# A change to a kernel

A Trainium2 kernel in Tile. Each change is traced through the code before it is run; then its result is given, and at the end why.

## The inputs

From the reference program:

~~~python
D_MODEL = 1024
BATCH = 1
SEQ = 256
DEPTH = 2
HEAD_DIM = 64
ATTN_BLOCK = 128
DIL_PATTERNS = ((128, 1), (512, 4), (2048, 16))
N_DIL = 3
DIL_HEADS = 6
CONV_WIDTH = 384
CONV_K = 3
NSA_Q_HEADS = 6
NSA_KV_HEADS = 2
NSA_GROUP = NSA_Q_HEADS // NSA_KV_HEADS
CMP_BLOCK = 32
CMP_STRIDE = 16
CMP_HIDDEN = 128
SEL_BLOCK = 64
N_SEL = 16
NSA_WINDOW = 512
N_NSA_BRANCH = 3
SWA_Q_HEADS = 6
SWA_KV_HEADS = 2
SWA_GROUP = SWA_Q_HEADS // SWA_KV_HEADS
SWA_WINDOW = 128
BRANCH_WIDTH = 384
N_BRANCH = 4
D_FF = 2816
N_EXPERTS = 8
TOP_K = 2
D_FF_EXPERT = 3584
PLE_DIM = 256
LN_EPS = 1e-5
ALPHA = (2 * DEPTH) ** 0.25
BETA = (8 * DEPTH) ** -0.25
NEG_INF = -1e30
DIL_WIDTH = N_DIL * DIL_HEADS * HEAD_DIM
NSA_KV_WIDTH = NSA_KV_HEADS * HEAD_DIM
SWA_KV_WIDTH = SWA_KV_HEADS * HEAD_DIM
N_IN = sum(COLUMN_SIZES)
kernel_name = 'hybrid_dilated_conv_nsa_swa_moe_deepnorm'
~~~

The reference program's inputs, by name, type and shape:

~~~text
x: float32 [1, 256, 1024]
p: float32 [2, 1, 256, 256]
w_in: float32 [2, 1024, 6418]
conv_w: float32 [2, 3, 384]
cmp_pos: float32 [2, 2, 32, 64]
cmp_w1: float32 [2, 2, 2048, 128]
cmp_b1: float32 [2, 2, 128]
cmp_w2: float32 [2, 2, 128, 64]
cmp_b2: float32 [2, 2, 64]
sinks: float32 [2, 6]
w_branch: float32 [2, 4, 384, 1024]
w_merge_gate: float32 [2, 4, 1024, 1024]
b_merge_gate: float32 [2, 4, 1024]
w_out: float32 [2, 1024, 1024]
ln_mix_g: float32 [2, 1024]
ln_mix_b: float32 [2, 1024]
ffn_w_gate: float32 [1, 1024, 2816]
ffn_w_up: float32 [1, 1024, 2816]
ffn_w_down: float32 [1, 2816, 1024]
w_router: float32 [1, 1024, 8]
b_router: float32 [1, 8]
moe_w_gate: float32 [1, 8, 1024, 3584]
moe_w_up: float32 [1, 8, 1024, 3584]
moe_w_down: float32 [1, 8, 3584, 1024]
ple_w: float32 [2, 256, 1024]
ple_gate_w: float32 [2, 1024, 1024]
ple_gate_b: float32 [2, 1024]
ln_ffn_g: float32 [2, 1024]
ln_ffn_b: float32 [2, 1024]
~~~

## The kernel

This version passes the check below. Parts that the changes do not touch are left out, as marked.

~~~python
from contextlib import ExitStack
import concourse.bass as bass
import concourse.tile as tile
from concourse import mybir
from concourse.masks import make_identity
F32 = mybir.dt.float32
F32R = mybir.dt.float32r
BF16 = mybir.dt.bfloat16
I32 = mybir.dt.int32
AF = mybir.ActivationFunctionType
ALU = mybir.AluOpType
AX = mybir.AxisListType
PSUM = bass.MemoryType.PSUM
P = 128
S = 256
NT = S // P
D = 1024
KD = D // P
DEPTH = 2
NF = 2816 // P
NE = 8
NBIG = 2
HP = P // 2
FE = 3584
NFB = FE // 512
NVC = 260
NV = 6 * NVC
WCOL = 4 * NVC
ALPHA = (2 * DEPTH) ** 0.25
EPS = 1e-5
BIG = 1e30
GELU_C = 0.7978845608028654
PP_CONV, PP_POS, PP_B1, PP_B2K, PP_BM, PP_N = 0, 9, 41, 43, 44, 76
Z_CMP, Z_QC, Z_KD, Z_CONV = 18, 22, 25, 29
RW_GM, RW_BM, RW_GF, RW_BF, RW_PB, RW_V2, RW_SK, RW_N = 0, 1024, 2048, 3072, 4096, 5120, 5184, 5190
def build(ctx, tc, d):
    nc = tc.nc
    v, sc, te, gp = nc.vector, nc.scalar, nc.tensor, nc.gpsimd
    sb = ctx.enter_context(tc.tile_pool(name="sb", bufs=1))
    dram = ctx.enter_context(tc.tile_pool(name="dram", bufs=1, space=bass.MemoryType.DRAM))
    NRAW, NWS, NGT, NZA = 3, 4, 16, 16
    def stile(shape, dt, tag, bufs=1, pool=sb):
        return pool.tile(shape, dt, tag=tag, name=tag, bufs=bufs)
# ... lines 44 to 50 left out
    def raw_half():
        if not spare:
            pair = stile([P, 2, WCOL], F32, "raw", NRAW)
            spare.extend((pair[:, 0], pair[:, 1]))
        return spare.pop(0)
    def raw_pair():
        spare.clear()
        return stile([P, 2, WCOL], F32, "raw", NRAW).rearrange("p a n -> p (a n)")
    def load(src, cols):
        raw = raw_half()
        nc.sync.dma_start(raw[:, :cols], src)
        return raw
    def split_into(hi, lo, src):
        return sc.copy(hi, src), v.tensor_tensor(lo, src, hi.bitcast(F32), ALU.subtract)
    def wsplit(src, cols):
        raw = load(src, cols)
        hi = stile([P, WCOL], F32R, "wh", NWS)
        lo = stile([P, WCOL], F32R, "wl", NWS)
        split_into(hi[:, :cols], lo[:, :cols], raw[:, :cols])
        return hi, lo
    def mm3(*jobs):
        late = []
        for ps, (ah, al), (bh, bl), asl, bsl, first, last, stream in jobs:
            te.matmul(ps, ah[asl], bh[bsl], start=first, stop=False)
            if stream == "a":
                te.matmul(ps, ah[asl], bl[bsl], start=False, stop=False)
                late.append((ps, al[asl], bh[bsl], last))
            else:
                te.matmul(ps, al[asl], bh[bsl], start=False, stop=False)
                late.append((ps, ah[asl], bl[bsl], last))
        for ps, lhs, rhs, last in late:
            te.matmul(ps, lhs, rhs, start=False, stop=last)
    def cs(c0, n):
        return (slice(None), slice(c0, c0 + n))
    def tok_proj(pss, n, wsrc, act, lag, keep=0):
        ws, kept = {}, []
        for k0 in range(n + lag):
            for t in range(NT):
                k = k0 - t * lag
                if not 0 <= k < n:
                    continue
                if k not in ws:
                    ws[k] = wsplit(wsrc(k), 1024)
                def step(k=k, t=t):
                    a, sl = act(k, t)
                    mm3(*[(pss[t][:, c * 512:(c + 1) * 512], a, ws[k], sl, cs(c * 512, 512), k == 0, k == n - 1, "b")
                          for c in range(2)])
                if t == NT - 1 and k >= n - keep:
                    kept.append(step)
                else:
                    step()
        return kept
    def feature_jobs(ps, w):
        return [(ps[:, :S], w, (xt_h, xt_l), cs(k * P, P), (slice(None), slice(None), k), k == 0, k == KD - 1, "a")
                for k in range(KD)]
    def rows_tile(i, off, n, tag="row", bufs=2):
        t = stile([P, n], F32, tag, bufs)
        nc.sync.dma_start(t, d["rows"][i:i + 1, off:off + n].broadcast_to([P, n]))
        return t
    xt_h = stile([P, NT, KD, P], F32R, "xth")
    xt_l = stile([P, NT, KD, P], F32R, "xtl")
# ... lines 112 to 128 left out
    def to_xt(bank, x, t):
        def half(q):
            ps = bank()
            for c in range(4):
                k = 4 * q + c
                te.transpose(ps[:, c * P:(c + 1) * P], x[:, k * P:(k + 1) * P], ident)
            split_into(xt_h[:, t, 4 * q:4 * q + 4, :], xt_l[:, t, 4 * q:4 * q + 4, :],
                       ps.rearrange("p (c n) -> p c n", c=4))
        return half
    with tc.tile_pool(name="psa", bufs=1, space=PSUM) as pa:
        def mm_ps():
            return pa.tile([P, 512], F32, tag="mm", name="mm", bufs=3)
        def po_ps():
            return pa.tile([P, 512], F32, tag="po", name="po", bufs=1)
        def sc_ps():
            return pa.tile([P, 1024], F32, tag="sc", name="sc", bufs=2)
        raw = raw_half()
        w0 = tuple(stile([P, WCOL], F32R, n, NWS) for n in ("wh", "wl"))
        for q in range(2):
            xr = stile([P, 4, S], F32, "x", 4)
            for a in range(0, 4, 2):
# ... lines 150 to 152 left out
                nc.sync.dma_start(raw[c], d["wz"][0, 0][c])
                split_into(*(z.rearrange("p t k n -> p k t n")[:, k:k + 2] for z in (xt_h, xt_l)),
                           xr[:, a:a + 2, :].rearrange("p k (t n) -> p k t n", t=NT))
                split_into(w0[0][c], w0[1][c], raw[c])
        pw_dram = dram.tile([NT, 2, P, 512], F32, name="pw_dram", tag="pw_dram")
        for i in range(DEPTH):
            with tc.tile_pool(name=f"mix{i}", bufs=1) as mp:
                def zmm(f):
                    w = w0 if i + f == 0 else wsplit(d["wz"][i, f], 1024)
                    ps = mm_ps()
                    mm3(*feature_jobs(ps, w))
                    return ps
                def ztile(f, scale=None, tag="za", bufs=NZA, off=0, width=S):
                    ps = zmm(f)
                    z = stile([P, width], F32, tag, bufs, mp)
                    if scale is None:
                        v.tensor_copy(z[:, off:off + S], ps[:, :S])
                    else:
                        sc.mul(z[:, off:off + S], ps[:, :S], scale)
                    return z
                NSC = -0.125
                za = {}
                def z_a(j):
                    for g in range(3):
                        za["q", g, j] = ztile(6 * j + 2 * g, NSC)
                        za["k", g, j] = ztile(6 * j + 2 * g + 1)
                vt = stile([P, NT, NV], F32, "vt", 1, mp)
                def z_v():
                    for c in range(6):
                        pst = [mm_ps() for _ in range(NT)]
                        w = [wsplit(d["wv"][i, 2 * c + half], WCOL) for half in range(2)]
                        for t in range(NT):
                            for half in range(2):
                                mm3(*[(pst[t][:, :NVC], (xt_h, xt_l), w[half],
                                       (slice(None), t, 4 * half + kk),
                                       cs(kk * NVC, NVC), half + kk == 0, half == 1 and kk == 3, "b")
                                      for kk in range(4)])
                        for t in range(NT):
                            (sc.copy if t else v.tensor_copy)(vt[:, t, c * NVC:(c + 1) * NVC], pst[t][:, :NVC])
                def branch_out(ps, hi, lo, scale):
                    sc.mul(hi, ps, scale)
                    v.scalar_tensor_tensor(lo, ps, scale, hi.bitcast(F32), ALU.mult, ALU.subtract)
                def new_branch():
                    return [(stile([P, S], F32R, "brh", 12, mp), stile([P, S], F32R, "brl", 12, mp)) for _ in range(3)]
                def soft_tile():
                    return stile([P, 3 * S], F32, "ms", 2, mp)
                def pt_tile():
                    return stile([P, 3 * S], F32, "pt", 2, mp)
                def sm(n):
                    return stile([P, n], F32, f"sm{n}", 6, mp)
                def softmax_rows(pe, st, spans):
                    n = len(spans)
                    for b, (o, w) in enumerate(spans):
                        sc.activation(pe[:, o:o + w], pe[:, o:o + w], AF.Exp, bias=st[:, b:b + 1], scale=-1.0,
                                      accum_out=st[:, n + b:n + b + 1])
                    v.reciprocal(st[:, 2 * n:3 * n], st[:, n:2 * n])
                def scale_rows(pe, f, spans):
                    for b, (o, w) in enumerate(spans):
                        v.tensor_scalar(pe[:, o:o + w], pe[:, o:o + w], f[:, b:b + 1], None, ALU.mult)
                def transposed(pe, nb):
                    pst = sc_ps()
                    for b in range(nb):
                        te.transpose(pst[:, b * P:(b + 1) * P], pe[:, b * P:(b + 1) * P], ident)
                    return pst
                def half(s):
                    return slice(64 * s, 64 * s + 64)
                def together(products, behind=False):
                    for n, (out, lhs, rhs, first, last) in enumerate(products):
                        ins = te.matmul(out, lhs, rhs, start=first, stop=last)
                        if n or behind:
                            tc.keep_in_program_order(ins)
                def pv(po, t, blocks):
                    todo = [blocks(s) for s in range(2)]
                    together([(po[half(s), t * P:(t + 1) * P], *todo[s][n], n == 0, n == len(todo[s]) - 1)
                              for n in range(len(todo[0])) for s in (1, 0)])
                def attn_a(j, br):
                    po = po_ps()
                    for t in range(NT):
                        nk = (t + 1) * P
                        n = 3 * nk
                        mask = (ma0 if t == 0 else ma1).rearrange("p g n -> p (g n)")
                        groups = ((0, 1),) if t == 0 else ((0,), (1,))
                        tiles = [sc_ps() for _ in groups]
                        pss = [tiles[0][:, 512 * s:] if t == 0 else tiles[s] for s in range(2)]
                        together([(pss[s][:, g * nk:(g + 1) * nk], za["q", g, j][half(s), t * P:(t + 1) * P],
                                   za["k", g, j][half(s), :nk], True, True) for g in range(3) for s in range(2)], t > 0)
                        where = {}
                        for heads in groups:
# ... lines 241 to 249 left out
                            pst = transposed(pe, 3 * nh * (t + 1))
                            pt = pt_tile()
                            sc.copy(pt[:, :nh * n], pst[:, :nh * n])
                            for b, s in enumerate(heads):
                                where[s] = pt[:, b * n:b * n + n]
                        def blocks(s):
                            return [(vt[:, kb, (g * 6 + 2 * j + s) * 64:(g * 6 + 2 * j + s) * 64 + 64],
                                     where[s][:, g * nk + kb * P:g * nk + (kb + 1) * P])
                                    for g in range(3) for kb in range(t + 1)]
                        pv(po, t, blocks)
                    branch_out(po[:, :S], br[j][0], br[j][1], 0.5)
                def attn_d(br, zq, zk):
                    for j in range(3):
                        po = po_ps()
                        tiles = [sc_ps() for _ in range(NT)]
                        together([(tiles[t][:, 512 * s:512 * s + (t + 1) * P], zq[j][half(s), t * P:(t + 1) * P],
                                   zk[half(s), :(t + 1) * P], True, True) for t in range(NT) for s in range(2)], j > 0)
                        pe = soft_tile()
                        st = sm(12)
                        es = sm(4)
                        spans = [(0, P), (P, P), (2 * P, S), (2 * P + S, S)]
                        for b, (o, w) in enumerate(spans):
                            t, s = divmod(b, 2)
                            h = 3 * s + j
                            v.tensor_tensor_reduce(pe[:, o:o + w], tiles[t][:, 512 * s:512 * s + w],
                                                   ma0[:, 0, :] if t == 0 else md1, 1.0, nsk[:, h:h + 1], ALU.add,
                                                   ALU.min, st[:, b:b + 1])
                            sc.activation(pe[:, o:o + w], pe[:, o:o + w], AF.Exp, bias=st[:, b:b + 1], scale=-1.0,
# ... lines 278 to 285 left out
                        pst = transposed(pe, 6)
                        pt = pt_tile()
                        sc.copy(pt, pst[:, :3 * S])
                        for t in range(NT):
                            pv(po, t, lambda s: [
                                (vt[:, kb, 1408 + s * 64:1408 + s * 64 + 64],
                                 pt[:, spans[2 * t + s][0] + kb * P:spans[2 * t + s][0] + (kb + 1) * P])
                                for kb in range(t + 1)])
                        branch_out(po[:, :S], br[j][0], br[j][1], 0.5)
                def compress():
                    gall = stile([P, 2, 16, 2, 16], F32, "row", 2)
                    gs = [gall[:, kv] for kv in range(2)]
                    for kv in range(2):
# ... lines 299 to 301 left out
                        for hd in range(2):
                            r = slice(64 * hd, 64 * hd + 64)
                            v.tensor_copy(f[0:64, hd, 0:256], ps[r, 0:256])
                            sc.copy(f[64:128, hd, 0:255], ps[r, 1:256])
# ... lines 306 to 323 left out
                    for kv in range(2):
                        c = slice(kv * 32, kv * 32 + 32)
                        v.tensor_scalar(hx[:, c], ps[:, kv * 64:kv * 64 + 32], pp[:, PP_B1 + kv:PP_B1 + kv + 1], None,
                                        ALU.add)
# ... lines 328 to 348 left out
                def nsa_gates():
                    gt = stile([P, NT, 3, 6], F32, "gtok", 1, mp)
                    flat = gt.rearrange("p t b h -> p t (b h)")
                    sc.activation(flat, vt[:, :, 1536:1554], AF.Tanh, scale=0.5)
                    v.tensor_scalar(flat, flat, 1.0, None, ALU.add)
                    v.tensor_scalar(gt[:, 0, 0, :], gt[:, 0, 0, :], vis, None, ALU.mult)
                    return gt
                def attn_c(br, zq, zs, zw, vc, gt):
# ... lines 357 to 359 left out
                    for j in range(3):
                        po = po_ps()
                        for t in range(NT):
                            nk = (t + 1) * P
                            mask = ma0[:, 0, :] if t == 0 else mc1
                            groups = ((0, 1),) if t == 0 else ((0,), (1,))
                            tiles = [sc_ps() for _ in groups]
                            pss = [tiles[0][:, 512 * s:] if t == 0 else tiles[s] for s in range(2)]
                            wo = 16 + nk if t == 0 else 512
                            together([(pss[s][:, o:o + w], zq[j][half(s), t * P:(t + 1) * P], z[half(s), :w], True, True)
                                      for z, o, w in ((zw, wo, nk), (zs, 0, 16 + nk)) for s in range(2)],
                                     j + t > 0)
                            where = {}
                            pc = pcs[(j + t) % 2]
                            for heads in groups:
# ... lines 375 to 399 left out
                                for b, s in enumerate(heads):
                                    te.transpose(pst[:, 512 + b * P:512 + (b + 1) * P], pc[:, s], ident)
                                pt = pt_tile()
                                sc.copy(pt[:, :512 + nh * P], pst[:, :512 + nh * P])
                                for b, s in enumerate(heads):
                                    where[s] = (pt[:, 2 * nk * b:2 * nk * (b + 1)], pt[:, 512 + b * P:512 + (b + 1) * P])
                            def blocks(s):
                                return [(vt[:, kb, 1152 + br_i * 128 + s * 64:1152 + br_i * 128 + s * 64 + 64],
                                         where[s][0][:, br_i * nk + kb * P:br_i * nk + (kb + 1) * P])
                                        for br_i in range(2) for kb in range(t + 1)] + [(vc[:, s], where[s][1])]
# ... lines 410 to 427 left out
                def gates(m):
                    gs = []
                    for j in range(KD):
                        w = wsplit(d["wmg"][i, m, j], 1024)
                        ps = mm_ps()
                        mm3(*feature_jobs(ps, w))
                        g = stile([P, S], F32, "gt", NGT, mp)
                        sc.activation(g, ps[:, :S], AF.Tanh, bias=bmh[:, m * 8 + j:m * 8 + j + 1], scale=0.5)
                        gs.append(g)
                    return gs
                def merge(m, br, gs, first, last):
                    for jp in range(4):
                        w = wsplit(d["wbr"][i, m, jp], 768)
                        for j2 in range(2):
                            j = 2 * jp + j2
                            ps = mm_ps()
                            mm3(*[(ps[:, :S], w, br[k], cs((j2 * 3 + k) * P, P), cs(0, S), k == 0, k == 2, "a")
                                  for k in range(3)])
                            dst = merged[j] if first else gs[j]
                            v.scalar_tensor_tensor(dst, gs[j], 1.0, ps[:, :S], ALU.add, ALU.mult)
                            if not first:
                                gp.tensor_tensor(merged[j], merged[j], gs[j], ALU.add)
                            if last:
                                hi = stile([P, S], F32R, "za", NZA, mp)
                                lo = stile([P, S], F32R, "za", NZA, mp)
                                split_into(hi, lo, merged[j])
                                m_split[j] = (hi, lo)
                br_a, br_b = new_branch(), new_branch()
# ... lines 456 to 466 left out
                def keep(ap, n, base, step, cm, fill=BIG):
                    gp.affine_select(ap, ap, pattern=[[step, n]], compare_op=ALU.is_ge, fill=fill, base=base,
                                     channel_multiplier=cm)
# ... lines 470 to 532 left out
                praw = stile([P, 2, S], F32, "ms", 2, mp)
                nc.sync.dma_start(praw, d["pt"][i])
                wp = stile([P, 3, WCOL], F32R, "vt", 1, mp)
                pe_h, pe_l = [], []
# ... lines 537 to 553 left out
                                        ALU.subtract)
                pso = [sc_ps() for _ in range(NT)]
                tok_proj(pso, KD, lambda k: d["wo"][i, k], lambda k, t: (m_split[k], cs(t * P, P)), 2)
                for t in range(NT):
                    for c in range(2):
                        ps = mm_ps()
                        ts, cc = cs(t * P, P), slice(c * 512, c * 512 + 512)
                        for k in range(2):
                            te.matmul(ps, pe_h[k][ts], wp[:, k, cc], start=(k == 0), stop=False)
                            te.matmul(ps, pe_l[k][ts], wp[:, k, cc], start=False, stop=False)
                        te.matmul(ps, pe_h[0][ts], wp[:, 2, cc], start=False, stop=False)
                        for n in range(2):
                            te.matmul(ps[:, n * S:(n + 1) * S], pe_h[1][ts], wl1[2 * c + n], start=False, stop=(n == 1))
                        for n in range(2):
                            o = stile([P, S], F32, "gt", NGT, mp)
                            sc.copy(o, ps[:, n * S:(n + 1) * S])
                            sc.dma_start(pw_dram[t, c][:, n * S:(n + 1) * S], o)
            with tc.tile_pool(name=f"chan{i}", bufs=1) as mp:
                x_new = []
                for t in range(NT):
                    xn = stile([P, D], F32, "x", 4)
                    def fill(c):
                        cc = cs(c * 512, 512)
                        v.scalar_tensor_tensor(xn[cc], x_tok[t][cc], ALPHA, pso[t][cc], ALU.mult, ALU.add)
                    layer_norm(xn, *rows, fill, to_xt(po_ps if t else mm_ps, xn, t))
                    x_new.append(xn)
                x_tok = x_new
                if i % 2 == 1:
                    route = moe_route(tc, d, stile, mm_ps, x_tok, xt_h, xt_l, split_into, mm3, ident, ones_bf)
                    moe_start, moe_run = moe(tc, d, mp, stile, route, split_into, raw_pair, (NRAW, NWS), ident)
                    moe_start(mm_ps)
                psg = [sc_ps() for _ in range(NT)]
                kept = tok_proj(psg, KD, lambda k: d["wpg"][i, k],
                                lambda k, t: ((xt_h, xt_l), (slice(None), t, k)), 2, 4 if i % 2 else 0)
                res, pb = [], []
                def embed(t):
                    if t == 0:
                        pb.append(rows_tile(i, RW_PB, D))
                    pw = [stile([P, 512], F32, "hl" if c else "hh", 2, mp) for c in range(2)]
                    for c in range(2):
                        nc.sync.dma_start(pw[c], pw_dram[t, c])
                    u = stile([P, D], F32, "x", 4)
                    v.tensor_tensor(u, psg[t], pb[0], ALU.add)
                    sc.activation(u, u, AF.Tanh, scale=0.5)
                    for c in range(2):
                        cc = cs(c * 512, 512)
                        v.scalar_tensor_tensor(u[cc], u[cc], 1.0, pw[c], ALU.add, ALU.mult)
                    if i % 2 == 0:
                        v.scalar_tensor_tensor(u, x_tok[t], ALPHA, u, ALU.mult, ALU.add)
                    res.append(u)
                for t in range(NT):
                    if kept:
                        kept.append(lambda t=t: embed(t))
                    else:
                        embed(t)
                if i % 2 == 0:
                    j = i // 2
                    psd = [sc_ps() for _ in range(NT)]
                    LAG = 4
                    def gate_up(f):
                        pair = []
                        for nm in ("fg", "fu"):
                            w = wsplit(d[nm][j, f], 1024)
                            ps = mm_ps()
                            mm3(*feature_jobs(ps, w))
                            pair.append(ps)
                        hs = stile([P, S], F32, "hs", 2, mp)
                        sc.activation(hs, pair[0][:, :S], AF.Silu)
                        v.tensor_tensor(hs, hs, pair[1][:, :S], ALU.mult)
                        hi = stile([P, S], F32R, "fh", LAG + 3, mp)
                        lo = stile([P, S], F32R, "fl", LAG + 3, mp)
                        split_into(hi, lo, hs)
                        return hi, lo
                    hs, wd = {}, {}
                    def down(f, t):
                        if not 0 <= f < NF:
                            return
                        if t == 0:
                            raw = load(d["fd"][j, f], 1024)
                            wd[f] = [stile([P, D], F32R, n, LAG + 2, mp) for n in ("dh", "dl")]
                            split_into(*wd[f], raw[:, :D])
                        mm3(*[(psd[t][:, c * 512:(c + 1) * 512], hs[f], wd[f], cs(t * P, P), cs(c * 512, 512),
                               f == 0, f == NF - 1, "b") for c in range(2)])
# ... lines 637 to 644 left out
                    for t in range(NT):
                        xn = res[t]
                        def fill(c):
                            cc = cs(c * 512, 512)
                            v.tensor_tensor(xn[cc], xn[cc], psd[t][cc], ALU.add)
                        layer_norm(xn, *rows, fill, to_xt(po_ps if t else mm_ps, xn, t))
                        x_new.append(xn)
                    x_tok = x_new
                else:
                    rows = []
                    moe_run((mm_ps, po_ps, sc_ps), kept, res, lambda:
                            rows.extend(rows_tile(i, o, D) for o in (RW_GF, RW_BF)), lambda t: v.scalar_tensor_tensor(res[t], x_tok[t], ALPHA, res[t], ALU.mult, ALU.add))
                    for t in range(NT):
                        xn = res[t]
                        layer_norm(xn, *rows, lambda c: None, lambda c: nc.sync.dma_start(
                            d["out"][t * P:(t + 1) * P, c * 512:(c + 1) * 512], xn[:, c * 512:(c + 1) * 512]))
def moe_route(tc, d, stile, mm_ps, x_tok, xt_h, xt_l, split_into, mm3, ident, ones_bf):
    nc = tc.nc
    v, sc, te, gp = nc.vector, nc.scalar, nc.tensor, nc.gpsimd
# ... lines 664 to 666 left out
    slots = [stile([P, P], F32, f"slots{n}") for n in range(2)]
    gp.iota(slots[0], pattern=[[1, P]], base=0, channel_multiplier=0, allow_small_or_imprecise_dtypes=True)
    gp.iota(slots[1].rearrange("p (h n) -> p h n", h=2), pattern=[[0, 2], [1, HP]], base=0, channel_multiplier=0,
            allow_small_or_imprecise_dtypes=True)
    wr = stile([P, KD * NE], F32, "wr")
# ... lines 672 to 675 left out
    wrl = stile([P, KD * NE], F32R, "wrl")
    split_into(wrh, wrl, wr)
    ps = mm_ps()
    mm3(*[(ps[:NE, :S], (wrh, wrl), (xt_h, xt_l), (slice(None), slice(k * NE, k * NE + NE)), (slice(None), slice(None), k),
           k == 0, k == KD - 1, "a") for k in range(KD)])
    lt = stile([NE, S], F32, "lt")
    v.tensor_scalar(lt, ps[:NE, :S], br, None, ALU.add)
    ps = mm_ps()
# ... lines 684 to 720 left out
    ps = mm_ps()
# ... lines 722 to 742 left out
    v.tensor_reduce(pos, hot, AX.X, ALU.add)
    over = stile([P, NE], F32, "over")
    cap = stile([P, NE], F32, "cap")
    v.tensor_scalar(cap, pos, float(NBIG), float(P - HP), ALU.is_lt, ALU.mult)
    v.tensor_scalar(cap, cap, float(HP), None, ALU.add)
    v.tensor_tensor(over, cnt, cap, ALU.subtract)
    most = stile([P, 1], F32, "cmax")
    v.tensor_reduce(most, over, AX.X, ALU.max)
    v.tensor_scalar(most, most, 0.0, None, ALU.max)
    cmi = stile([P, 1], I32, "cmi")
    v.tensor_copy(cmi, most)
    hot = stile(sq, F32, "hot")
    v.tensor_tensor(hot, pos.unsqueeze(1).broadcast_to(sq), eidx.unsqueeze(2).broadcast_to(sq), ALU.is_equal)
    prod = stile(sq, F32, "hprod", 2)
    v.tensor_tensor(prod, hot, eidx.unsqueeze(1).broadcast_to(sq), ALU.mult)
    order = stile([P, NE], F32, "order")
    v.tensor_reduce(order, prod, AX.X, ALU.add)
    orderi = stile([P, NE], I32, "orderi")
    v.tensor_copy(orderi, order)
    srank = stile(sh, F32, "srank")
    scomb = stile(sh, F32, "scomb")
    for dst, src in ((srank, rank), (scomb, comb)):
        for t in range(NT):
            prod = stile(sq, F32, "hprod", 2)
            v.tensor_tensor(prod, hot, src[:, t].unsqueeze(1).broadcast_to(sq), ALU.mult)
            v.tensor_reduce(dst[:, t], prod, AX.X, ALU.add)
    return dict(comb=comb, rank=rank, cap=cap, cmi=cmi, x=x_tok, slots=slots, idx=idx, order=orderi, srank=srank,
                scomb=scomb)
def moe(tc, d, mp, stile, r, split_into, raw_pair, bufs, ident):
    nc = tc.nc
    v, sc, te, gp = nc.vector, nc.scalar, nc.tensor, nc.gpsimd
    slots, x = r["slots"], r["x"]
    NRAW, NWS = bufs
    NMR = 8
    count = [0]
    def pair(src):
        n = count[0]
        count[0] += 1
        raw = stile([P, 2 * D], F32, "mraw", NMR, mp) if n % (NMR + NRAW) < NMR else raw_pair()[:, :2 * D]
        nc.sync.dma_start(raw, src)
        return raw[:, :D], raw[:, D:]
    def wsplit(raw):
        hi, lo = (stile([P, WCOL], F32R, x, NWS) for x in ("wh", "wl"))
        last[:] = split_into(hi[:, :D], lo[:, :D], raw)
        return hi, lo
    last = []
    def cols(c0, n):
        return (slice(None), slice(c0, c0 + n))
    mm, tr = te.matmul, te.transpose
    def mm3(jobs):
        late = []
        for ps, (ah, al), (bh, bl), asl, bsl, first, last_ in jobs:
            mm(ps, ah[asl], bh[bsl], start=first, stop=False)
            mm(ps, al[asl], bh[bsl], start=False, stop=False)
            late.append((ps, ah[asl], bl[bsl], last_))
        for ps, lhs, rhs, last_ in late:
            mm(ps, lhs, rhs, start=False, stop=last_)
    class Big:
        def __init__(self, bank, src, rk, wcol):
            self.src, self.wcol, self.bank = src, wcol, bank
            self.pm = stile([P, NT, P], F32, "pm", 2, mp)
            for t in range(NT):
                v.tensor_scalar(self.pm[:, t], slots[0], rk(t), None, ALU.is_equal)
            self.eh, self.el = (stile([P, KD, P], F32R, x) for x in ("xth", "xtl"))
            self.steps = [lambda q=q: self.gather(q) for q in range(4)] + [self.scatter_matrix]
        def gather(self, q):
            ps = self.bank()
            for k in range(2 * q, 2 * q + 2):
                for t in range(NT):
                    mm(ps[cols((k % 2) * P, P)], x[t][cols(k * P, P)], self.pm[:, t], start=(t == 0), stop=(t == NT - 1))
            split_into(self.eh[:, 2 * q:2 * q + 2], self.el[:, 2 * q:2 * q + 2],
                       ps[:, :2 * P].rearrange("p (c n) -> p c n", c=2))
        def scatter_matrix(self):
            self.pt = stile([P, S], F32R, "pt", 2, mp)
            ps = self.bank()
            for t in range(NT):
                tr(ps[cols(t * P, P)], self.pm[:, t], ident)
            sc.copy(self.pt, ps[:, :S])
        def gate_up(self, pb, f, between):
            pg, pu = pb.gu(), pb.gu()
            for kk in range(4):
                for raw, ps in zip(pair(self.src("mgu", f * 4 + kk)), (pg, pu)):
                    w = wsplit(raw)
                    mm3([(ps, (self.eh, self.el), w, (slice(None), 2 * kk + a), cols(a * 512, 512),
                          kk + a == 0, kk == 3 and a == 1) for a in range(2)])
                    between()
            return pg, pu
        def activate(self, gu, behind_split=True):
            pg, pu = gu
            h = stile([P, 512], F32, "h", 2, mp)
            with ExitStack() as behind:
                if last and behind_split:
                    behind.enter_context(tc.issue_after(last[0].ins))
                    behind.enter_context(tc.issue_after(last[1].ins))
                sc.activation(h, pg, AF.Silu)
                v.tensor_tensor(h, h, pu, ALU.mult)
            return h
        def transposed(self, ps, h):
            for a in range(4):
                tr(ps[cols(a * P, P)], h[cols(a * P, P)], ident)
            hh = stile([P, 512], F32R, "hh", 2, mp)
            hl = stile([P, 512], F32R, "hl", 2, mp)
            split_into(hh, hl, ps)
            return hh, hl
        def new_dn(self, pb):
            self.dn = pb.dn
        def down(self, ht, f, between=None):
            for a in range(4):
                if between is not None and a == 2:
                    between()
                n = 4 * f + a
                if a % 2 == 0:
                    raw = pair(self.src("md", n // 2))
                w = wsplit(raw[a % 2])
                mm3([(self.dn[c], ht, w, cols(a * P, P), cols(c * 512, 512), n == 0, n == 4 * NFB - 1)
                     for c in range(2)])
        def finish(self, ax, acc):
            ys = [stile([P, 2, 512], F32R, "ys", 2, mp) for _ in range(2)]
            def half(c):
                split_into(ys[c][:, 0], ys[c][:, 1], self.dn[c])
            def scatter(c, t):
                cc = cols(c * 512, 512)
                ps = ax()
                for part in range(2):
                    mm(ps, self.pt[cols(t * P, P)], ys[c][:, part], start=(part == 0), stop=(part == 1))
                v.scalar_tensor_tensor(acc[t][cc], ps, self.wcol(t), acc[t][cc], ALU.mult, ALU.add)
            return [lambda c=c: half(c) for c in range(2)] + \
                [lambda c=c, t=t: scatter(c, t) for c in range(2) for t in range(NT)]
    hidden = [stile([P, 512], F32, f"hsm{n}", 1, mp) for n in range(2)]
    scatters = [stile([P, 2, S], F32, f"pts{n}", 1, mp) for n in range(2)]
    made_small = [0]
    class Small:
        def __init__(self, bank, src, rk, wcol):
            self.src, self.wcol, self.bank = src, wcol, bank
            self.pm = stile([P, NT, P], F32, "pm", 2, mp)
            for t in range(NT):
                v.tensor_scalar(self.pm[:, t], slots[1], rk(t), None, ALU.is_equal)
            self.xe = stile([P, KD, HP], F32, "xes", 2, mp)
            self.turn = 0
            self.pt = scatters[made_small[0] % 2]
            made_small[0] += 1
            self.steps = [lambda q=q: self.gather(q) for q in range(2)] + [self.scatter_matrix]
        def gather(self, q):
            ps = self.bank()
            for k in range(4 * q, 4 * q + 4):
                for t in range(NT):
                    mm(ps[cols((k % 4) * HP, HP)], x[t][cols(k * P, P)], self.pm[:, t, :HP], start=(t == 0),
                              stop=(t == NT - 1))
            sc.copy(self.xe[:, 4 * q:4 * q + 4], ps[:, :4 * HP].rearrange("p (c n) -> p c n", c=4))
        def scatter_matrix(self):
            ps = self.bank()
            for t in range(NT):
                tr(ps[cols(t * P, P)], self.pm[:, t], ident)
            for c in range(2):
                half = slice(HP * c, HP * c + HP)
                sc.copy(self.pt[half, c], ps[half, :S])
        def gate_up(self, pb, f, between):
            ps = pb.gu()
            for kk in range(4):
                w = pair(self.src("mgu", f * 4 + kk))[::-1]
                for a in range(2):
                    k = 2 * kk + a
                    for s in range(2):
                        mm(ps[HP * s:HP * s + HP], self.xe[:, k], w[s][cols(a * 512, 512)], start=(k == 0),
                                  stop=(k == KD - 1))
                between()
            return ps
        def activate(self, ps, behind_split=True):
            h = hidden[self.turn]
            self.turn = 1 - self.turn
            sc.activation(h[:HP], ps[HP:], AF.Silu)
            v.tensor_tensor(h[:HP], h[:HP], ps[:HP], ALU.mult)
            return h
        def transposed(self, ps, h):
            for a in range(4):
                tr(ps[cols(a * P, P)], h[cols(a * P, P)], ident)
            ht = stile([P, 4, HP], F32, "hts", 2, mp)
            sc.copy(ht, ps.rearrange("p (a n) -> p a n", a=4)[:, :, :HP])
            return ht
        def new_dn(self, pb):
            self.dn = pb.dns
        def down(self, ht, f, between=None):
            for a in range(4):
                if between is not None and a == 2:
                    between()
                n = 4 * f + a
                if a % 2 == 0:
                    raw = pair(self.src("md", n // 2))
                w = raw[a % 2]
                for c in range(2):
                    mm(self.dn[HP * c:HP * c + HP], ht[:, a], w[cols(c * 512, 512)], start=(n == 0),
                              stop=(n == 4 * NFB - 1))
        def finish(self, ax, acc, apart=False):
            y = stile([P, 512], F32, "ysm", 1, mp)
            def copy():
                sc.copy(y, self.dn)
            def scatter(c, t):
                cc = cols(c * 512, 512)
                ps = ax()
                rows = slice(HP * c, HP * c + HP) if apart else slice(None)
                mm(ps, self.pt[rows, c, t * P:(t + 1) * P], y[rows], start=True, stop=True)
                v.scalar_tensor_tensor(acc[t][cc], ps, self.wcol(t), acc[t][cc], ALU.mult, ALU.add)
            return [copy] + [lambda c=c, t=t: scatter(c, t) for t in range(NT) for c in range(2)]
    LEAD, TRAIL = 2, 4
    bigs, smalls = list(range(NBIG)), [NE - 1, *range(NBIG, NE - 1)]
    following = dict([*zip(bigs, bigs[1:]), *zip(smalls, smalls[1:])])
    rest = [(i, f) for i in bigs for f in range(NFB)]
    steps = NFB * len(smalls) - LEAD - TRAIL
    blocks = []
    for n, b in enumerate((i, f) for i in smalls for f in range(NFB)):
# ... lines 953 to 956 left out
    def source(i):
        if i == NE - 1:
            return lambda nm, n: d[nm][0, n]
        def src(nm, n):
            if i not in ids:
                ids[i] = nc.values_load(r["order"][0:1, i:i + 1], engines=[mybir.EngineType.SP], min_val=0, max_val=NE - 1,
                                        skip_runtime_bounds_check_because="a sum over a one-hot row of 0 to 7")
            return d[nm][bass.ds(ids[i], 1), n].rearrange("o p c -> p (o c)")
        return src
    def make(i, bank):
        if i == NE - 1:
            return Small(bank, source(i), lambda t: r["rank"][:, t, 0:1], lambda t: r["comb"][:, t, 0:1])
        return (Big if i < NBIG else Small)(bank, source(i), lambda t: r["srank"][:, t, i:i + 1],
                                            lambda t: r["scomb"][:, t, i:i + 1])
    first = []
    def start(bank):
        first.append(make(smalls[0], bank))
        for step in first[0].steps:
            step()
    class Banks:
        def __init__(self, one, other, two):
            self.gu, self.two, self.held = one, two, None
            self.pair, self.turn = (other, lambda: self.banks()[1][:, 512:]), 1
        def banks(self):
            if self.held is None:
                self.held = self.two(), self.two()
            return self.held
        @property
        def dn(self):
            a = self.banks()[0]
            return a[:, :512], a[:, 512:]
        @property
        def dns(self):
            return self.banks()[1][:, :512]
        def ax(self):
            self.turn = 1 - self.turn
            return self.pair[self.turn]()
    def run(banks, early, acc, final_rows, residual):
        pb = Banks(*banks)
        ax = pb.ax
        side = []
        for n in range(2):
            v.memset(hidden[n][HP:], 0.0)
            for c in range(2):
                v.memset(scatters[n][HP * (1 - c):HP * (1 - c) + HP, c], 0.0)
        def between():
            todo = early if early else side
            if todo:
                todo.pop(0)()
        with tc.manual_schedule(engines={mybir.EngineType.PE}):
            made = {smalls[0]: first[0]}
            waiting = {Big: None, Small: None}
            for n, (i, f) in enumerate(blocks):
                cur = made[i]
                kind = type(cur)
                while f == 0 and any(step in side for step in cur.steps):
                    between()
                if waiting[kind] is not None and waiting[kind][3] == []:
                    side.insert(0, waiting[kind][4])
                last_big = waiting[Big] if kind is Small and (bigs[-1], NFB - 1) in blocks[:n] else None
                if last_big is not None and last_big[3] == []:
                    side.insert(0, last_big[4])
                coming = bigs[0] if n == 0 else following.get(i) if f == (2 if kind is Small else NFB - 1) else None
                alone = n > 0 and kind is Small and blocks[n + 1:n + 2] != [] and blocks[n + 1][0] < NBIG and len(side) == 0
                gu = cur.gate_up(pb, f, (lambda: None) if alone else between)
                while early:
                    between()
                if coming is not None:
                    made[coming] = make(coming, ax)
                    side.extend(made[coming].steps)
                if n == len(blocks) - 12:
                    final_rows()
                if n in (4, 5):
                    side.append(lambda t=n - 4: residual(t))
                for w in ([last_big] if last_big is not None else []) + ([waiting[kind]] if waiting[kind] is not None else []):
                    po, ph, pf, ht, _ = w
                    while not ht:
                        between()
                    if n == len(blocks) - 1 and po is cur:
                        h = cur.activate(gu, False)
                        ht_last = []
                        po.down(ht[0], pf, lambda: ht_last.append(cur.transposed(ax(), h)))
                        cur.down(ht_last[0], f)
                        break
                    po.down(ht[0], pf)
                    waiting[type(po)] = None
                    if pf == NFB - 1:
                        side.extend(po.finish(ax, acc))
                else:
                    h = cur.activate(gu)
                    if f == 0:
                        cur.new_dn(pb)
                    ht = []
                    turn = lambda o=cur, h=h, ht=ht: ht or ht.append(o.transposed(ax(), h))
                    waiting[kind] = (cur, h, f, ht, turn)
                    if kind is Small and blocks[n + 1][0] < NBIG:
                        side.insert(1, turn)
# ... lines 1054 to 1059 left out
        def others(src, rk, wc):
            o = Big(ax, src, lambda t: rk[:, t:t + 1], lambda t: wc[:, t:t + 1])
            for step in o.steps:
                step()
            o.new_dn(pb)
            for f in range(NFB):
                h = o.activate(o.gate_up(pb, f, lambda: None))
                o.down(o.transposed(ax(), h), f)
            for step in o.finish(ax, acc):
                step()
        with tc.If(most > 0):
            with tc.For_i(0, NE, 1) as e:
                sh = [P, NT, NE]
                hot = stile(sh, F32, "ohot", 1, mp)
# ... lines 1074 to 1081 left out
                v.tensor_tensor(rk, rk, base, ALU.subtract)
                others(lambda nm, n: d[nm][bass.ds(e, 1), n].rearrange("o p c -> p (o c)"), rk, wc)
                v.tensor_scalar(ecur, ecur, 1.0, None, ALU.add)
            rk = stile([P, NT], F32, "ork", 1, mp)
            v.tensor_scalar(rk, r["rank"][:, :, 0], -float(HP + P), None, ALU.add)
            others(lambda nm, n: d[nm][0, n], rk, r["comb"][:, :, 0])
    return start, run
def _layout(a):
    import numpy as np
    f = {k: np.asarray(x) for k, x in a.items()}
    def kt(w, n):
        *lead, k, m = w.shape
        return w.reshape(*lead, k // P, P, m).swapaxes(-3, -2).reshape(*lead, P, k // P * m)
    def ktiles(w):
        *lead, k, m = w.shape
        w = w.reshape(*lead, k // P, P, m // P, P)
        n = len(lead)
        w = w.transpose(*range(n), n + 2, n + 1, n, n + 3)
        return w.reshape(*lead, m // P, P, k)
# ... lines 1101 to 1107 left out
    def span(nm, c, n):
        return np.arange(off[nm] + c, off[nm] + c + n)
    def pair(nm, j):
        return np.concatenate([span(nm, j * 64, 64), span(nm, (3 + j) * 64, 64)])
    def za(j):
        return [span(nm, (g * 6 + 2 * j) * 64, P) for g in range(3) for nm in ("qa", "ka")]
# ... lines 1114 to 1152 left out
    out["xt"] = x.T.reshape(KD, P, S).transpose(1, 0, 2)
    out["pt"] = f["p"].reshape(DEPTH, S, 2, P).transpose(0, 3, 2, 1)
    pp = np.zeros((DEPTH, P, PP_N), x.dtype)
    pp[:, :, PP_CONV:PP_CONV + 9] = f["conv_w"].reshape(DEPTH, 3, 3, P).transpose(0, 3, 2, 1).reshape(DEPTH, P, 9)
# ... lines 1157 to 1166 left out
def kernel(**inputs):
# ... lines 1168 to 1173 left out
    for k, a in arrays.items():
        d[k] = nc.dram_tensor(f"in_{k}", a.shape, mybir.dt.from_np(a.dtype), kind="ExternalInput").ap()
    d["out"] = nc.dram_tensor("out_0", (S, D), F32, kind="ExternalOutput").ap()
    with tile.TileContext(nc) as tc, ExitStack() as ctx:
        build(ctx, tc, d)
    r = run_bass_kernel_spmd(nc, [{f"in_{k}": a for k, a in arrays.items()}], core_ids=[0])
    return r.results[0]["out_0"].reshape(1, S, D)
~~~

## The check

Each version is built for the chip and then run in the instruction-level simulator with its race detector on. The run must end, and the outputs must be finite and agree with the reference within bounds. A version can fail by a data race, a semaphore race, a deadlock, NaN or inf, wrong values, a read of memory that it has not written, or a refusal by the build. The simulator fills memory that was never written with NaN and refuses most reads of bytes that still belong to an earlier tile. Tile gives a tile its slot at its first write; tiles of one tag take their slots in the order in which the code first writes them, while other ready work may be reordered; a deadlock over slots is found when the kernel is built.

## Change 1, to the kernel above

~~~diff
--- before.py
+++ after.py
@@ -584,12 +584,12 @@
                     moe_start(mm_ps)
                 psg = [sc_ps() for _ in range(NT)]
                 kept = tok_proj(psg, KD, lambda k: d["wpg"][i, k],
-                                lambda k, t: ((xt_h, xt_l), (slice(None), t, k)), 2, 4 if i % 2 else 0)
+                                lambda k, t: ((xt_h, xt_l), (slice(None), t, k)), 2, 2 if i % 2 else 0)
                 res, pb = [], []
                 def embed(t):
                     if t == 0:
                         pb.append(rows_tile(i, RW_PB, D))
-                    pw = [stile([P, 512], F32, "hl" if c else "hh", 2, mp) for c in range(2)]
+                    pw = [stile([P, 512], F32, "hl" if c else "hh", 2 - i % 2, mp) for c in range(2)]
                     for c in range(2):
                         nc.sync.dma_start(pw[c], pw_dram[t, c])
                     u = stile([P, D], F32, "x", 4)
@@ -773,7 +773,7 @@
     v, sc, te, gp = nc.vector, nc.scalar, nc.tensor, nc.gpsimd
     slots, x = r["slots"], r["x"]
     NRAW, NWS = bufs
-    NMR = 8
+    NMR = 9
     count = [0]
     def pair(src):
         n = count[0]
@@ -813,7 +813,7 @@
             split_into(self.eh[:, 2 * q:2 * q + 2], self.el[:, 2 * q:2 * q + 2],
                        ps[:, :2 * P].rearrange("p (c n) -> p c n", c=2))
         def scatter_matrix(self):
-            self.pt = stile([P, S], F32R, "pt", 2, mp)
+            self.pt = stile([P, S], F32R, "pt", 1, mp)
             ps = self.bank()
             for t in range(NT):
                 tr(ps[cols(t * P, P)], self.pm[:, t], ident)
@@ -829,7 +829,7 @@
             return pg, pu
         def activate(self, gu, behind_split=True):
             pg, pu = gu
-            h = stile([P, 512], F32, "h", 2, mp)
+            h = stile([P, 512], F32, "h", 1, mp)
             with ExitStack() as behind:
                 if last and behind_split:
                     behind.enter_context(tc.issue_after(last[0].ins))
@@ -840,8 +840,8 @@
         def transposed(self, ps, h):
             for a in range(4):
                 tr(ps[cols(a * P, P)], h[cols(a * P, P)], ident)
-            hh = stile([P, 512], F32R, "hh", 2, mp)
-            hl = stile([P, 512], F32R, "hl", 2, mp)
+            hh = stile([P, 512], F32R, "hh", 1, mp)
+            hl = stile([P, 512], F32R, "hl", 1, mp)
             split_into(hh, hl, ps)
             return hh, hl
         def new_dn(self, pb):
@@ -857,17 +857,19 @@
                 mm3([(self.dn[c], ht, w, cols(a * P, P), cols(c * 512, 512), n == 0, n == 4 * NFB - 1)
                      for c in range(2)])
         def finish(self, ax, acc):
-            ys = [stile([P, 2, 512], F32R, "ys", 2, mp) for _ in range(2)]
+            ys = [None, None]
             def half(c):
-                split_into(ys[c][:, 0], ys[c][:, 1], self.dn[c])
+                y = stile([P, 2, 512], F32R, "ys", 1, mp)
+                ys[c] = y[:, 0], y[:, 1]
+                split_into(*ys[c], self.dn[c])
             def scatter(c, t):
                 cc = cols(c * 512, 512)
                 ps = ax()
                 for part in range(2):
-                    mm(ps, self.pt[cols(t * P, P)], ys[c][:, part], start=(part == 0), stop=(part == 1))
+                    mm(ps, self.pt[cols(t * P, P)], ys[c][part], start=(part == 0), stop=(part == 1))
                 v.scalar_tensor_tensor(acc[t][cc], ps, self.wcol(t), acc[t][cc], ALU.mult, ALU.add)
-            return [lambda c=c: half(c) for c in range(2)] + \
-                [lambda c=c, t=t: scatter(c, t) for c in range(2) for t in range(NT)]
+            return [f for c in range(2) for f in
+                    (lambda c=c: half(c), *(lambda c=c, t=t: scatter(c, t) for t in range(NT)))]
     hidden = [stile([P, 512], F32, f"hsm{n}", 1, mp) for n in range(2)]
     scatters = [stile([P, 2, S], F32, f"pts{n}", 1, mp) for n in range(2)]
     made_small = [0]
@@ -916,7 +918,7 @@
         def transposed(self, ps, h):
             for a in range(4):
                 tr(ps[cols(a * P, P)], h[cols(a * P, P)], ident)
-            ht = stile([P, 4, HP], F32, "hts", 2, mp)
+            ht = stile([P, 4, HP], F32, "hts", 1, mp)
             sc.copy(ht, ps.rearrange("p (a n) -> p a n", a=4)[:, :, :HP])
             return ht
         def new_dn(self, pb):
@@ -1003,7 +1005,7 @@
             todo = early if early else side
             if todo:
                 todo.pop(0)()
-        with tc.manual_schedule(engines={mybir.EngineType.PE}):
+        with tc.manual_schedule(engines={mybir.EngineType.PE, mybir.EngineType.SP}):
             made = {smalls[0]: first[0]}
             waiting = {Big: None, Small: None}
             for n, (i, f) in enumerate(blocks):
~~~

### Trace

1. The diff, hunk by hunk.
 - `tok_proj(..., 4 if i % 2 else 0)` becomes 2: fewer kept projection steps for i = 1, on `psg`, `wh` and `wl`.
 - `embed`: tags `hh`/`hl` take `2 - i % 2` slots, so one for i = 1.
 - `NMR` 8 → 9: one more `mraw` slot, and a cycle of 12 in `pair`.
 - `Big`: `pt`, `h`, `hh` and `hl` each go from 2 slots to 1.
 - `Big.finish`: `ys` is made inside `half(c)` with one slot; step order becomes half 0, two scatters, half 1, two scatters.
 - `Small.transposed`: `hts` goes from 2 to 1.
 - `manual_schedule` now covers PE and SP.

2. Kept steps. With keep = 2, `k >= n - keep` selects k = 6 and 7 at t = 1, so `early` holds 2 steps plus embed(0) and embed(1), 4 in all. Block 0 is a Small with four `between()` calls, and `while early: between()` empties any rest. Psg is therefore read before `new_dn` asks for the two `sc` tiles. The weights for k = 6 and 7 occupy two of 4 `wh` slots, and a Small never calls `wsplit`. No cycle arises here.

3. Embed on one `hh` slot and one `hl` slot. embed(1) loads `pw` after embed(0)'s `v.scalar_tensor_tensor(u[cc], ..., pw[c], ...)`. SP waits for that VectorE read, which depends on psg[0], pb and pw only. Its PE work was issued earlier. With SP in program order, the wait ends.

4. Space. `mraw` grows by 2·1024·4 = 8192 bytes per partition. Savings are pt 1024, h 2048, hh 2048, hl 2048, ys 4096 and hts 1024, which come to 12288. The `chan1` pool shrinks.

5. SP in order. The DMAs are `pair`, embed's loads and `final_rows`. A pair waits for the readers of an earlier `mraw` pair, or for an older `raw`. Those readers are PE matmuls or splits already emitted. `final_rows` reuses `row` after pb has been read in block 0. None of these waits points forward by itself.

6. `h` on one slot. Big block f writes h in `activate`, at the end of the block. Its transposes run through `turn` in the next Big block, and `while not ht: between()` forces them before `po.down`, after which the next `activate` comes. h(f) is dead before h(f+1) is written. `hh`/`hl`: down(f-1) is emitted in block f, and the turn for f enters `side` only at the next Big block. The order is write, four reads, write, so one slot serves.

7. `hts` on one slot, last block. `po.down(ht[0], pf, lambda: ...)` calls `transposed` at a == 2, while the old ht is still needed for a = 2 and 3. Could the new copy hold up those reads? PE order is transposes, matmuls a = 2 and 3, then `cur.down`. The matmuls read the old ht, raw and dn, none of them fed by the new `sc.copy(ht, ...)`. That copy waits for the release, then `cur.down` follows. It loses overlap only.

8. `ys` on one slot. half(1) waits for the two scatters of c = 0, which precede it. Could expert 1's `down` overwrite dn before half(1) reads it? finish(0) enters `side` in block (1, 0); expert 1's first `down` is in block (1, 1), after a Big `gate_up` with eight `between()` calls, and there are at most a turn and six finish steps in front (plus whatever already stood in `side`). half(1) is the fourth finish step. No fault shows in the printed lines.

9. `pt` on one slot. When is expert 1's pt written against the last read of expert 0's? In block (0, 6), `following.get(0)` is 1 and f == NFB - 1 = 6, so after gate_up `made[1] = make(1, ax)` and `side.extend(made[1].steps)`: gathers 0 to 3, then `scatter_matrix`. At block (1, 0), `while f == 0 and any(step in side for step in cur.steps): between()` drains all five before gate_up. Expert 0's f = 6 is still in `waiting[Big]`; its `down` comes after gate_up of (1, 0), and only then `side.extend(po.finish(ax, acc))`. `last_big` cannot bring it forward, since it requires `(bigs[-1], NFB - 1)` among earlier blocks. Lines 953 to 956, which interleave blocks, are left out, but `rest` lists expert 0 before expert 1 and the argument needs only that.

10. The emitted order is therefore: expert 1 `tr(ps ...)` twice and `sc.copy(self.pt, ps[:, :S])`; later, expert 0's four scatters with `mm(ps, self.pt[cols(t * P, P)], ...)`. With one slot, expert 1's copy cannot be placed until pt(0) is released, after the fourth scatter. With two slots the two tiles coexisted.

11. Is anything ahead of those scatters stuck behind the copy? The copy is the reader of `ps = self.bank()`, which is `ax()`. `ax` alternates two places: the single `po` bank, and `banks()[1][:, 512:]`. Until the copy has run, that place cannot be written again. The following `ax()` calls include expert 0's turn for f = 6, required by `while not ht`, then scatter(0, 0) and scatter(0, 1). The second `ax()` call after scatter_matrix lands on the blocked place, at the latest at scatter(0, 0). PE is in program order under `manual_schedule`, so that write stops every later PE instruction.

12. The cycle: copy of pt(1) → release of pt(0) → scatters (0,0) to (1,1) of expert 0 → PE write into the `ax` place still holding pt(1)'s transposes → copy of pt(1). Reordering on ScalarE cannot break it, because the edges are a slot and a bank. The tag has one slot, so pt(1) has no other slot to go to. Correcting the comfort of step 6: single slots hold for h, hh and hl because their readers precede the next write, which fails for pt. Expert 0's `eh`/`el` on one slot are different, as their last reader is gate_up (0, 6), before `make`.

13. Weighing. Steps 2 to 8 close. The pt cycle holds on every schedule with PE in program order, and it is one over slots, so the build should find it before any run. The expected result is a deadlock.

Verdict before the run: it deadlocks (chance of passing: 4 in 100).

### Result

The version deadlocked.

~~~text
DeadlockException: Deadlock detected!
Tile pt_13274 (needed by I-13277, InstTensorCopy from kernel.py::820) is waiting for a slot of tag 'pt' (without tag= or offset=, a tile's tag is its name) of pool 'chan1' (bufs=1); all of that tag's slots are held by pt_11368.
Tile wh_13416 (needed by I-13418, InstTensorCopy from kernel.py::64) is waiting for a slot of tag 'wh' (without tag= or offset=, a tile's tag is its name) of pool 'sb' (bufs=4); all of that tag's slots are held by wh_13357, wh_13375, wh_13394, wh_13404.
Tile mraw_13480 (needed by I-13481, InstDMACopy from kernel.py::782) is waiting for a slot of tag 'mraw' (without tag= or offset=, a tile's tag is its name) of pool 'chan1' (bufs=9); all of that tag's slots are held by mraw_13290, mraw_13296, mraw_13305, mraw_13318, mraw_13324, mraw_13330, mraw_13336, mraw_13342, mraw_13458.
If the tiles on a line above must be live at the same time, raise bufs= for their tag or give some of them another tag.
  line 1179, in kernel: with tile.TileContext(nc) as tc, ExitStack() as ctx:
~~~

## Trying a fix

Steps 9 to 12 found this fault: `pt_13274`, expert 1's copy at line 820, waits in `chan1` (bufs=1) for `pt_11368`, expert 0's. The `wh` and `mraw` lines are queues behind it. Both `pt` tiles must coexist, so only that count returns to 2.

~~~diff
--- before.py
+++ after.py
@@ -814,5 +814,5 @@
                        ps[:, :2 * P].rearrange("p (c n) -> p c n", c=2))
         def scatter_matrix(self):
-            self.pt = stile([P, S], F32R, "pt", 1, mp)
+            self.pt = stile([P, S], F32R, "pt", 2, mp)
             ps = self.bank()
             for t in range(NT):
~~~

With two slots the copy of expert 1 runs before the scatters of expert 0, so the `ax` place frees and the cycle opens. The second slot costs 1024 bytes per partition; savings of 11264 still exceed the 8192 of the ninth `mraw` slot. The other single slots have their readers emitted before the next write. The remaining risk is SP in program order, or the later half(1) against left-out block order; both look safe. Chance of passing: 88 in 100.

The patched version passed the check.

The run confirms the cause: the build completes and the checked outputs agree, though the patched version was not run on a chip. The patch cures the fault, giving up only the `pt` cut. Holding back `scatter_matrix` could serve too. The forecast's "readers emitted before the next write" is false for `hts`: in the last block `transposed` writes at `a == 2`, before the old `ht`'s reads for `a` 2 and 3. The passing run tested the kept hunks together; no run tested each one by itself.

## Why change 1 failed

The rule comes from the code and the message: with `bufs=1`, a second `pt` tile is placed only after the first one's last reader. Before the change, two slots let expert 1's `scatter_matrix` be written ahead of expert 0's `scatter` steps. The repair restores that for the check; the other reductions stay in the passing version.

On a chip. The build stops while the instructions are being ordered, so no program exists and nothing reaches a chip.

The trace in hindsight. Steps 9 to 12 decided it, and the `pt` line of the message confirms the slot wait. The message does not name the blocked PE instruction.

Step 6, "four reads", is a wrong count: in one `down`, `hh` is read by 16 matmuls (4 values of `a`, 2 of `c`, 2 each) and `hl` by 8. The order it argues still holds.

Step 9 has the `while` draining "all five"; that is only an upper bound. Eight `mraw` tiles, 13290 to 13342, lie between `pt_13274` and `wh_13357`, spaced like the pairs of a Small, so `scatter_matrix` was likely popped in a Small block. PE likely stopped there too, earlier than scatter (0, 0), which step 11 gave as the latest point.

Step 9 touched left-out lines 953 to 956. The pass settles the doubts about single `h`, `hh`, `hl`, `hts`, `ys` and SP order together, for this check.

To carry over. When a tag is cut to one slot in a software-pipelined loop, compare where the next owner's write is emitted with where the previous owner's last read is emitted. If the write comes first and its stalled copy holds a bank that in-order PE must reuse before that read, the build deadlocks.
